# A change to a kernel

A Trainium2 kernel in raw Bass. Each change is traced through the code before it is run; then its result is given, and at the end why.

## The inputs

From the reference program:

~~~python
D_MODEL = 2048
BATCH = 1
SEQ = 512
DEPTH = 1
DEC_BATCH = 8
DEC_SEQ = 1
PAST_LEN = 4096
PAGE_SIZE = 128
D_MIX = D_MODEL
LRU_WIDTH = D_MIX // 2
LRU_HEADS = 8
LRU_BLOCK = LRU_WIDTH // LRU_HEADS
LRU_C = 8.0
CONV_W = 4
GDN_HEADS = 8
GDN_DK = 128
GDN_DV = (D_MIX - LRU_WIDTH) // GDN_HEADS
GDN_QK_WIDTH = GDN_HEADS * GDN_DK
GDN_V_WIDTH = GDN_HEADS * GDN_DV
GDN_CONV_DIM = 2 * GDN_QK_WIDTH + GDN_V_WIDTH
GDN_CHUNK = 64
IN_COLS = 2 * LRU_WIDTH + GDN_CONV_DIM + GDN_V_WIDTH + 2 * GDN_HEADS
N_MEM = 256
XA_HEADS = 4
XA_HEAD_DIM = D_MODEL // XA_HEADS
XA_WIDTH = XA_HEADS * XA_HEAD_DIM
D_FF = -(-8 * D_MODEL // (3 * 256)) * 256
EPS = 1e-6
kernel_name = 'hymba_rglru_gdn_memxattn_decoder_step'
F32 = jnp.float32
~~~

The reference program's inputs, by name, type and shape:

~~~text
x_prompt: float32 [1, 512, 2048]
x_sample: float32 [8, 1, 2048]
mem_prompt: float32 [1, 256, 2048]
state_lru_conv: float32 [1, 8, 3, 1024]
state_lru_h: float32 [1, 8, 1024]
state_gdn_conv: float32 [1, 8, 3, 3072]
state_gdn_S: float32 [1, 8, 8, 128, 128]
cache_mem_k: float32 [1, 8, 256, 4, 512]
cache_mem_v: float32 [1, 8, 256, 4, 512]
norm_mix_pre: float32 [1, 2048]
norm_mix_post: float32 [1, 2048]
w_in: float32 [1, 2048, 6160]
lru_conv_w: float32 [1, 4, 1024]
lru_conv_b: float32 [1, 1024]
lru_gate_x_w: float32 [1, 8, 128, 128]
lru_gate_x_b: float32 [1, 1024]
lru_gate_a_w: float32 [1, 8, 128, 128]
lru_gate_a_b: float32 [1, 1024]
lru_lambda: float32 [1, 1024]
gdn_conv_w: float32 [1, 4, 3072]
gdn_A_log: float32 [1, 8]
gdn_dt_bias: float32 [1, 8]
gdn_norm_w: float32 [1, 128]
w_out: float32 [1, 2048, 2048]
norm_xa_pre: float32 [1, 2048]
norm_xa_post: float32 [1, 2048]
norm_mem: float32 [1, 2048]
xa_wq: float32 [1, 2048, 2048]
xa_wk: float32 [1, 2048, 2048]
xa_wv: float32 [1, 2048, 2048]
xa_wo: float32 [1, 2048, 2048]
norm_ffn_pre: float32 [1, 2048]
norm_ffn_post: float32 [1, 2048]
ffn_w_gate: float32 [1, 2048, 5632]
ffn_w_up: float32 [1, 2048, 5632]
ffn_w_down: float32 [1, 5632, 2048]
~~~

## The kernel

This version passes the check below. Parts that the changes do not touch are left out, as marked.

~~~python
from contextlib import ExitStack
import itertools
import concourse.bass as bass
from concourse import mybir
from concourse.alu_op_type import AluOpType as ALU
ACT = mybir.ActivationFunctionType
AX_X = mybir.AxisListType.X
F32 = mybir.dt.float32
F32R = mybir.dt.float32r
P = 128
EPS = 1e-6
KS = 4
COLS = 256
RAW = 4
SPLIT = 2
class Gemm:
    def __init__(self, name, sources, iters, blocks, slabs, chunks, high, low, memory=False, tokens=None):
# ... lines 18 to 20 left out
        self.per_slab, self.width = (KS // 2, COLS * 2) if memory else (KS, COLS)
# ... lines 22 to 31 left out
    def acc(self, j):
        return (self.block0 + j) % 2
# ... lines 34 to 39 left out
def build(nc, i, o):
    D = i["w_out"].shape[2]
# ... lines 42 to 44 left out
    HALF = T // 2
    NC = D // P
# ... lines 47 to 53 left out
    MT = M // P
# ... lines 55 to 62 left out
    norm_names = ["norm_mix_pre", "norm_mix_post", "norm_xa_pre", "norm_xa_post", "norm_mem", "norm_ffn_pre", "norm_ffn_post"]
# ... lines 64 to 70 left out
    with ExitStack() as ctx:
# ... lines 72 to 97 left out
        def sem(name):
            name = IN_SEQUENCE.get(name, (name, 0))[0]
            if name not in sems:
                sems[name] = ctx.enter_context(nc.semaphore(name))
            return sems[name]
        ident = sb("ident", [P, P])
# ... lines 104 to 107 left out
        ssq, ms, root, rstd_rows = (small[:, k] for k in range(4))
        row_groups = [(0, MT), (MT, MT + TT + 1)]
        CH = NC * T * 4
# ... lines 111 to 116 left out
        XH, XL, H0, H1, M0, W0 = (arena0 + k * CH for k in range(6))
        GROUP = [slice(SEQ // 2, T), slice(0, SEQ // 2)]
        GN = [T - SEQ // 2, SEQ // 2]
# ... lines 120 to 122 left out
        def at(name, shape, dt, offset):
            return nc.alloc_sbuf_tensor_at(name, shape, dt, offset=offset)
        xpad = at("xpad", [P, 2, PADDED], F32, CONV)
        conved = at("conved", [P, CONVED], F32, CONVED0)
        conv_state = at("conv_state", [P, CC, B * (TAPS - 1)], F32, STATE0)
        h0 = at("h0", [P, LC, B], F32, HZERO0)
        edge = at("edge", [P, CC, EDGE], F32, EDGE0)
        w_raw = at("w_raw", [P, RAW, KS, COLS], F32, W0)
        w_high = at("w_high", [P, SPLIT, KS, COLS], F32R, W0 + RAW * SLAB)
        w_low = at("w_low", [P, SPLIT, KS, COLS], F32R, W0 + (RAW + SPLIT) * SLAB)
        x_high = at("x_high", [P, NC, T], F32R, XH)
        x_low = at("x_low", [P, NC, T], F32R, XL)
        mem_high = at("mem_high", [P, NC, M], F32R, H0)
        mem_low = at("mem_low", [P, NC, M], F32R, H0 + NC * M * 4)
        x_rows = at("x_rows", [P, TT, D], F32, H1)
        mem_rows = at("mem_rows", [P, MT, D], F32, M0)
        xs_rows = at("xs_rows", [P, D], F32, M0)
        kv_out = at("kv_out", [P, 2, MT, 2 * COLS], F32, M0 + D * 4)
        assert 2 * MT * 2 * COLS <= D
# ... lines 142 to 147 stand in the diff
        lx = at("lx", [P, LC * T], F32, M0)
        gy = at("gy", [P, LC * T], F32, M0 + CH // 2)
        qkv = at("qkv", [P, GC * T], F32, H0)
        z = at("z", [P, H * T], F32, H0 + GC * T * 4)
        edge_rows = at("edge_rows", [P, CC * P], F32, M0)
        HT = H * T * 4
        CHUNK = T * 4
        lru_w = at("lru_w", [P, 2, LC, P], F32, H0)
        gate_a = at("gate_a", [P, LC, T], F32, H0 + LC * CHUNK)
        gate_x = at("gate_x", [P, LC, T], F32, H0 + 2 * LC * CHUNK)
        lru_a = at("lru_a", [P, LC, T], F32, H0 + GC * CHUNK)
        assert 2 * LC * P * 4 <= LC * CHUNK and GC == 3 * LC
        HG = H // 2
        GT = HG * P * 4
        top = [XH]
        def more(name, shape, dt=F32):
# ... lines 164 to 174 left out
        assert top[0] <= XH + HALF_X
        top[0] = XH + HALF_X
        half_t, inv_t, inv = (tiles(n) for n in ("half_t", "inv_t", "inv"))
        S = tiles("S")
# ... lines 179 to 212 left out
        sp = [more(f"softplus{k}", [P, SPW]) for k in range(6)]
# ... lines 214 to 311 left out
        q_high = [at("q_high0", [P, NC, GN[0]], F32R, H1), at("q_high1", [P, NC, GN[1]], F32R, XH)]
        q_low = [at(f"q_low{g}", [P, NC, GN[g]], F32R, at0 + NC * GN[g] * 4) for g, at0 in enumerate((H1, XH))]
# ... lines 314 to 316 left out
        SCALE = float(D // XH_) ** -0.5
# ... lines 318 to 321 left out
        x0_high, x0_low = (at(n, [P, NC, GN[0]], F32R, XH + k * NC * GN[0] * 4) for k, n in enumerate(("x0_high", "x0_low")))
        RING0 = XH + 2 * NC * GN[0] * 4
# ... lines 324 to 348 left out
        ps = ctx.enter_context(nc.psum_tensor("ps", [P, 8, 512], F32))
        def cols(w, it, j, blocks, col0, k0, kn, width=COLS):
            rows = w[0].rearrange("(k p) n -> p k n", p=P)
            return rows[:, k0:k0 + kn, bass.ds(it * (blocks * width) + (col0 + j * width), width)]
# ... lines 353 to 360 left out
        def beta_g(it, j, s):
            c = IN_COLS - 2 * H
            rows = i["w_in"][0].rearrange("(k p) n -> p k n", p=P)[:, s * KS:(s + 1) * KS]
            return [(slice(0, H), rows[:, :, c:c + H]), (slice(32, 32 + H), rows[:, :, c + H:c + 2 * H])]
# ... lines 365 to 387 left out
        first_gemm, last_gemm = gemms[0], gemms[-1]
# ... lines 389 to 436 left out
        row_tiles = ([(mem_rows[:, t, :], P, norm_mem_row) for t in range(MT)]
                     + [(x_rows[:, t, :], P, norm_x_row) for t in range(TT)] + [(xs_rows[:], B, norm_x_row)])
        turns = []
        for t, (rows, n, _) in enumerate(row_tiles):
# ... lines 441 to 449 left out
        def turn_bank(k):
            return 1 + 2 * (k % TURN_BANKS)
# ... lines 452 to 461 left out
        LEVEL = {"tensor": (["half_ready"], ["inv_ready"], ["inv_t_ready"]), "vector": (["half"], [], ["inv_t"]), "scalar": ([], ["inv"], [])}
# ... lines 463 to 466 left out
        def in_order(e):
# ... lines 468 to 470 left out
            for n in range(TT):
                more_chunks = n + 1 < TT
                for l in levels[1:]:
                    ahead, turned, behind = LEVEL[e]
                    out += [(f"{k}{l}", n) for k in ahead + (turned if l >= 2 else [])]
# ... lines 476 to 493 left out
        def free_banks(g, p):
            return 4 - g.acc(p // SL) * 4
# ... lines 496 to 534 left out
        def gemm_convolved(engine, split, g, after_block, first, second, beside=None):
# ... lines 536 to 556 left out
        def _(pool):
            pool.memset(ones[:], 1.0).then_inc(sem("consts"), 1)
            pool.memset(ident[:], 0.0).then_inc(sem("consts"), 1)
            pool.memset(xpad[:, :, 0:TAPS - 1], 0.0).then_inc(sem("consts"), 1)
            pool.wait_ge(sem("consts"), 2)
            pool.affine_select(out=ident[:], in_=ident[:], compare_op=ALU.not_equal, fill=1.0, base=0,
# ... lines 563 to 565 left out
            for g, name in ((g_wk, "p_mem_k"), (g_wv, "p_mem_v")):
                out = o[name][0, 0].rearrange("(t p) h d -> p t (h d)", p=P)
                def store(it):
                    for j in range(g.blocks):
                        pool.wait_ge(sem("acc_taken"), g.block(it, j) + 1)
                        pool.dma_start(out[:, :, bass.ds((it * g.blocks + j) * g.width, g.width)],
                                       kv_out[:, g.acc(j)]).then_inc(sem(f"kv_stored{g.acc(j)}"), 16)
# ... lines 573 to 598 left out
            for k, n in enumerate(("gdn_A_log", "gdn_dt_bias")):
                pool.dma_start(row_par[:, k, :], i[n].to_broadcast([P, H])).then_inc(sem("row_par_loaded"), 16)
# ... lines 601 to 611 left out
            def per_head(t, n, g):
                return t[:, n * H + g * HG:n * H + (g + 1) * HG].rearrange("p (h a) -> p h a", a=1).to_broadcast([P, HG, P])
            up, low = (t[:].rearrange("p (a j) -> p a j", a=1).to_broadcast([P, HG, P]) for t in (upper, lower))
# ... lines 615 to 651 left out
            def normed(n):
                pool.wait_ge(*after("o_inverse", 1))
                v = qkv[:].rearrange("p (c t) -> p c t", t=T)[:, 2 * H:3 * H, n * P:(n + 1) * P]
                r = o_root[:].rearrange("p (h n) -> p h n", n=TT)[:, :, n:n + 1].to_broadcast([P, H, P])
# ... lines 656 to 682 left out
            def load_query(b):
                pool.dma_start(q_wide[b % 2][:], q_mid[b:b + 1, :].to_broadcast([P, D])).then_inc(sem(f"q_wide{b % 2}"), 16)
# ... lines 685 to 747 left out
                    pool.wait_ge(sem("out_added"), c)
                    pool.tensor_tensor(ssum[:], ssum[:], sq[:, c % 2], ALU.add).then_inc(sem("out_added"), 1)
            pool.wait_ge(sem("x_last"), 16 * 2)
            for c in range(NC // 2):
                pool.wait_ge(sem("post_last"), c + 1)
                pool.tensor_tensor(last(c), last(c), ffn_out[:, c], ALU.add).then_inc(sem("x_new_first"), 1)
            pool.wait_ge(sem("stored"), 16 * (6 + 2 + 2))
        @block_.sync
        def _(sp):
            def load(g, it, jj):
                if g.name != first_gemm.name or type(it) is not int or it * g.blocks * g.slabs + jj >= RAW:
                    sp.wait_ge(sem("w_low_ready"), g.slab(it, jj) - (RAW - 1))
                parts = g.sources(it, jj // g.slabs, jj % g.slabs)
                kn = min(g.per_slab, g.chunks - jj % g.slabs * g.per_slab)
                for where, source in parts:
                    sp.dma_start(g.slab_of(w_raw, (g.slab0 + jj) % RAW)[:, 0:kn, where],
# ... lines 764 to 770 stand in the diff
                v = v.rearrange("(r p) -> r p", p=P) if len(v.shape) == 1 else v.rearrange("j (c p) -> j c p", p=P)
                if len(v.shape) == 3:
                    for j in range(TAPS):
                        m = n // TAPS
                        sp.dma_start(par_rows[r + j * m:r + (j + 1) * m, tile, :], v[j]).then_inc(sem("par_loaded"), 16)
                else:
                    sp.dma_start(par_rows[r:r + n, tile, :], v).then_inc(sem("par_loaded"), 16)
            for c0, cn, src in ((0, W, "state_lru_conv"), (W, QKV, "state_gdn_conv")):
                sp.dma_start(state_rows[0:B * (TAPS - 1), c0:c0 + cn],
                             i[src][0].rearrange("b j n -> (b j) n")).then_inc(sem("par_loaded"), 16)
            sp.dma_start(h0_rows[0:B, :], i["state_lru_h"][0]).then_inc(sem("par_loaded"), 16)
# ... lines 782 to 788 stand in the diff
                    sp.wait_ge(sem("slab_used"), g_out[0].slab0)
                    for b in range(B):
                        sp.dma_start(s_S[:, b * H:(b + 1) * H, :], i["state_gdn_S"][0, b].rearrange("h k v -> k h v")).then_inc(sem(f"s_S_loaded{b // 4}"), 16)
                    for b in range(B):
                        sp.wait_ge(sem("s_S_new"), (b + 1) * H // 4)
                        sp.dma_start(o["s_gdn_S"][0, b].rearrange("h k v -> k h v"), s_S[:, b * H:(b + 1) * H, :]).then_inc(sem("s_S_stored"), 16)
                    sp.wait_ge(sem("s_S_stored"), 16 * B)
                if g.name == g_ly.name:
                    sp.wait_ge(sem("slab_used"), g_lx.slab0)
                    for k, n in enumerate(("lru_gate_a_w", "lru_gate_x_w")):
                        sp.dma_start(lru_w[:, k], i[n][0].rearrange("h i j -> i h j")).then_inc(sem("lru_w_loaded"), 16)
                def loads(it, g=g):
                    for jj in range(g.blocks * g.slabs):
                        load(g, it, jj)
                if g.name == first_gemm.name:
                    for jj in range(RAW, g.blocks * g.slabs):
                        load(g, 0, jj)
                loop(sp, 1 if g.name == first_gemm.name else 0, g.iters, loads)
            gate_rows, up_rows, down_rows = (i[n][0].rearrange("(k p) n -> p k n", p=P) for n in ("ffn_w_gate", "ffn_w_up", "ffn_w_down"))
            def load_up(u, k):
                n = 4 * u + k
                if type(n) is not int or n >= 4:
                    sp.wait_ge(sem("w_low"), n - 3)
                for half, rows in enumerate((up_rows, gate_rows)):
                    sp.dma_start(raw[k][:].rearrange("p a (b m) c -> p (a b) m c", m=2)[:, :, half],
                                 rows[:, KS * k:KS * (k + 1), bass.ds(u * P, P)]).then_inc(sem(f"raw_loaded{k}"), 16)
# ... lines 815 to 854 left out
                sp.wait_ge(*after("y_copied", (q + 1) * (TT + 1)))
                d = slice(q * 512, (q + 1) * 512)
                sp.dma_start(o["y_prompt"][0, :, d].rearrange("(t p) d -> p t d", p=P), y_rows[:, :, d]).then_inc(sem("y_stored"), 16)
                sp.dma_start(o["y_sample"][:, 0, d], ys_rows[0:B, d]).then_inc(sem("y_stored"), 16)
            sp.wait_ge(sem("y_stored"), 16 * 8)
        @block_.scalar
        def _(act):
            def row_squares(tiles):
                for t in tiles:
                    rows, n, _ = row_tiles[t]
                    act.wait_ge(sem(f"rows{t}"), 16)
                    if t:
                        act.wait_ge(sem("row_squares"), t)
                    act.activation(squares_out[0:n], rows[0:n], ACT.Square, accum_out=ssq[0:n, t:t + 1]).then_inc(sem("row_squares"), 1)
            def row_root(k):
                act.wait_ge(sem("row_means"), k + 1)
# ... lines 871 to 878 stand in the diff
                if not (g.name == first_gemm.name and type(it) is int and it * g.blocks * g.slabs + jj < SPLIT):
                    act.wait_ge(sem("slab_used"), g.slab(it, jj) - (SPLIT - 1))
                act.activation(w_high[:, slot], w_raw[:, (g.slab0 + jj) % RAW], ACT.Copy).then_inc(sem("w_high_ready"), 1)
            def turn_high(n):
                for k in n:
                    t, c, per, rows, to = turns[k]
                    act.wait_ge(sem("turned"), k + 1)
                    act.activation(to[0], ps[:, turn_bank(k), 0:per * rows].rearrange("p (c t) -> p c t", c=per),
                                   ACT.Copy).then_inc(sem("turn_high"), 1)
# ... lines 888 to 893 stand in the diff
                def body(it, end=False):
                    for j in range(g.blocks):
                        for s in range(g.slabs if peel and type(it) is int and j == 0 else SPLIT, g.slabs + SPLIT):
                            if s == g.slabs and end and j == g.blocks - 1:
                                break
                            if taken and s == g.slabs + SPLIT - 1:
                                taken(it, j)
                            split_high(g, it, j * g.slabs + s)
                        (final if final and end and j == g.blocks - 1 else rest)(it, j)
                if peel:
                    body(0)
                loop(act, peel, g.iters - last, body)
                if last:
                    body(g.iters - 1, True)
            def acc_ready(g, it, j):
                act.wait_ge(sem("slab_used"), g.slab(it, (j + 1) * g.slabs - 1) + 1)
                return g.acc(j) * 4
            def take_kv(g):
                def evacuate(it, j):
# ... lines 913 to 920 stand in the diff
                def body(it):
                    for j in range(g.blocks):
                        for s in range(SPLIT, g.slabs + SPLIT):
                            split_high(g, it, j * g.slabs + s)
                            if g.name == first_gemm.name:
                                n = (it * g.blocks + j) * g.slabs + s - SPLIT
                                if n in SQUARES_AT:
                                    row_squares([SQUARES_AT[n]])
                                if n == ROOT_AT:
                                    row_root(1)
                        take_kv(g)(it, j)
                if g.name == first_gemm.name:
                    for it in range(g.iters):
                        body(it)
                else:
                    loop(act, 0, g.iters, body)
            gemm_kv(g_wk)
            act.wait_ge(sem("row_squares"), len(row_tiles))
# ... lines 939 to 942 left out
            def take_convolved(g, func, out, c0):
                def pad(m):
                    def evacuate(it, j):
# ... lines 946 to 948 left out
                        first = type(it) is int and c0 == 0 and it == 0 and j == 0
                        if not first:
                            act.wait_ge(sem("convolved"), done - 1)
                        acc = ps[:, b + 2 * m:b + 2 * m + 2, 0:HALF]
                        x = xpad[:, m]
                        windows = x[:, S0:PADDED].rearrange("p (b j) -> p b j", j=TAPS)
                        act.activation(x[:, TAPS - 1:TAPS - 1 + HALF], acc[:, 0], ACT.Copy)
                        act.activation(x[:, TAPS - 1 + HALF:S0], acc[:, 1, 0:SEQ - HALF], ACT.Copy)
                        act.activation(windows[:, :, TAPS - 1], acc[:, 1, SEQ - HALF:HALF], ACT.Copy)
                        act.activation(windows[:, :, 0:TAPS - 1],
                                       conv_state[:, bass.ds(done, 1), :].rearrange("p a (b j) -> p (a b) j", b=B), ACT.Copy)
                        ins = act.activation(edge[:, bass.ds(done, 1), :].rearrange("p a e -> p (a e)"),
                                             acc[:, 1, HALF - EDGE:HALF], ACT.Copy)
# ... lines 962 to 993 left out
            def lru_gates(p):
                if p == 0:
                    act.wait_ge(*after("lam_abs", 1))
                    act.activation(lam[1][:], lam[1][:], ACT.Exp, scale=-1.0).then_inc(sem("lam_exp"), 1)
# ... lines 998 to 1009 left out
            def lru_roots(it, j, q):
                if type(it) is int and it == 0:
# ... lines 1012 to 1016 left out
                    elif k < 4:
                        act.activation(gate_a[:, e], gate_a[:, e], ACT.Tanh, scale=-0.5).then_inc(sem("lru_tanh"), 1)
# ... lines 1019 to 1021 left out
            def activated(it, j):
                if type(it) is int and it == 1 and j == 1:
# ... lines 1024 to 1027 left out
            def heads_beside(p):
# ... lines 1029 to 1033 left out
                if p == 2:
                    act.wait_ge(*after("sp_abs", 1))
                    act.activation(sp[1][:], sp[1][:], ACT.Exp, scale=-1.0).then_inc(sem("sp_exp"), 1)
# ... lines 1037 to 1065 left out
            def sample_diagonal(u):
# ... lines 1067 to 1070 left out
                for m in range(SD):
                    ins = act.activation(s_diag[u % 2][:, m], s_rows[:, 0], ACT.Copy, scale=ident[:, SD * u + m:SD * u + m + 1])
                ins.then_inc(sem("s_diag"), 1)
            def sample_decay(u):
                for m in range(SD * u, SD * u + SD):
                    ins = act.activation(s_S[:, m], s_S[:, m], ACT.Copy, scale=s_bg[:, 1, m:m + 1])
# ... lines 1077 to 1079 left out
            def by_head(dst, k, scale, n, g):
                for h in range(HG):
                    m = n * H + g * HG + h
                    ins = act.activation(dst[g][:, h], ps[:, k, h * P:(h + 1) * P], ACT.Copy, scale=scale[:, m:m + 1])
# ... lines 1084 to 1092 left out
            def decays(n):
                for g in range(2):
                    act.wait_ge(*step("distance", g, n))
                    act.activation(decay[g][:], decay[g][:], ACT.Exp, scale=-1.0).then_inc(chunk_sem("decay", g), 1)
# ... lines 1097 to 1151 left out
            def state(n):
                for g in range(2):
                    act.wait_ge(*step("v_new_ready", g, n))
                    act.activation(vb[n % 2][g][:], bank(4 * g), ACT.Copy, scale=-1.0).then_inc(chunk_sem("v_new", g), 1)
# ... lines 1156 to 1196 left out
            def take_branch(g, j):
                b = acc_ready(g_out[g], 0, j)
                acc = ps[:, b:b + 2, 0:GN[g]]
                if g * DB + j:
                    act.wait_ge(sem("post_added"), g * DB + j)
                act.activation(post_sq[:, :, 0:GN[g]], acc, ACT.Square).then_inc(sem("post_squared"), 1)
                act.activation(branch[g][:, 2 * j:2 * j + 2], acc, ACT.Copy).then_inc(sem("acc_taken"), 1)
# ... lines 1204 to 1212 left out
            def new_high(g, c):
                w = NORM["norm_xa_pre"] + c
                act.wait_ge(sem("x_new"), g * NC + c + 1)
                act.activation(q_high[g][:, c], xt[:, c, GROUP[g]], ACT.Copy, scale=par[:, w:w + 1]).then_inc(sem("norm_high"), 1)
# ... lines 1217 to 1232 left out
            for p in range(SLABS):
# ... lines 1234 to 1238 left out
                if piece(p - 1, 5) is not None:
# ... lines 1240 to 1242 left out
            for p in range(SLABS):
# ... lines 1244 to 1248 left out
                if piece(p - 1, 7) is not None:
# ... lines 1250 to 1261 left out
            def exponentials(h, t):
# ... lines 1263 to 1266 left out
                act.activation(probs[h % 2][:, t], ps[:, h % 2 * 2 + t // 2, t % 2 * M:(t % 2 + 1) * M], ACT.Exp, bias=stats[:, 0, n:n + 1],
                               scale=SCALE, accum_out=stats[:, 1, n:n + 1]).then_inc(sem("exponentials"), 1)
# ... lines 1269 to 1292 left out
            def take_o(k, j):
                g = O_GROUP[k]
                b = acc_ready(g_o[k], 0, j)
                acc = ps[:, b:b + 2, 0:GN[g]]
                act.wait_ge(sem("post_added"), (2 + k) * DB + j)
                act.activation(post_sq[:, :, 0:GN[g]], acc, ACT.Square).then_inc(sem("post_squared"), 1)
                if g:
                    ins = act.activation(xa_out[:, 2 * j:2 * j + 2, GROUP[g]], acc, ACT.Copy)
                else:
                    for m in range(2):
                        w = NORM["norm_xa_post"] + 2 * j + m
                        ins = act.activation(xa_out[:, 2 * j + m, GROUP[g]], acc[:, m], ACT.Copy, scale=par[:, w:w + 1])
                ins.then_inc(sem("acc_taken"), 1)
            def sample_exponentials():
                act.wait_ge(*after("s_max", 1))
                act.activation(s_probs[0:B * XH_], ps[0:B * XH_, 2, 0:M], ACT.Exp, bias=s_stats[0:B * XH_, 1:2], scale=SCALE,
# ... lines 1309 to 1360 left out
            def high_of_raw(n, k):
                act.wait_ge(sem(f"raw_loaded{k}"), 32 * ((n - k) // 4 + 1) if type(n) is int else (n - k) * 8 + 32)
# ... lines 1363 to 1376 left out
            def pre_normed(kp):
# ... lines 1378 to 1386 left out
                for k in range(2):
                    c = NORM["norm_ffn_pre"] + 2 * kp + k
                    ins = act.activation(xn[kp % 2][:, 2 * k:2 * k + 2].rearrange("p a t -> p (a t)"), x[:, k], ACT.Copy, scale=par[:, c:c + 1])
# ... lines 1390 to 1470 left out
            for k in range(4 * (TT + 1)):
                q, t = k // (TT + 1), k % (TT + 1)
                rows, y = (P, y_rows[:, t]) if t < TT else (B, ys_rows[0:B])
                act.wait_ge(*after("y_turned", k + 1))
                act.activation(y[:, q * 512:(q + 1) * 512], ps[0:rows, k % 6, :], ACT.Copy).then_inc(sem("y_copied"), 1)
        @block_.vector
        def _(dve):
# ... lines 1478 to 1484 left out
                NS = B * (TAPS - 1)
                dve.wait_ge(*after("small_turned", 2))
                dve.tensor_copy(conv_state[:, 0:LC, :], ps[:, 3, 0:LC * NS].rearrange("p (c s) -> p c s", s=NS))
                dve.tensor_copy(h0[:], ps[:, 3, LC * NS:LC * NS + LC * B].rearrange("p (c b) -> p c b", b=B)).then_inc(sem("small_copied"), 1)
                for k in range(2):
                    dve.wait_ge(*after("small_turned", 3 + k))
                    c = LC + k * GC // 2
                    dve.tensor_copy(conv_state[:, c:c + GC // 2, :],
                                    ps[:, 5 + 2 * k, 0:GC // 2 * NS].rearrange("p (c s) -> p c s", s=NS)).then_inc(sem("small_copied"), 1)
            def row_rstd(k):
                a, b = row_groups[k]
                dve.wait_ge(sem("row_squares"), b)
                dve.tensor_scalar(ms[:, a:b], ssq[:, a:b], 1.0 / D, EPS, ALU.mult, ALU.add).then_inc(sem("row_means"), 1)
                dve.wait_ge(sem("row_roots"), k + 1)
                dve.reciprocal(rstd_rows[:, a:b], root[:, a:b]).then_inc(sem("row_rstd"), 1)
                dve.wait_ge(sem("row_rstd"), k + 1)
# ... lines 1501 to 1507 stand in the diff
                for k in n:
                    t, c, per, rows, to = turns[k]
# ... lines 1510 to 1517 stand in the diff
                dve.wait_ge(sem("w_high_ready"), g.slab(it, jj) + 1)
                dve.tensor_tensor(w_low[:, slot], w_raw[:, (g.slab0 + jj) % RAW], w_high[:, slot].bitcast(F32),
                                  ALU.subtract).then_inc(sem("w_low_ready"), 1)
            def gemm(g, evacuate, peel=0):
                last = g.name in (last_gemm.name, g_z.name)
                taken, rest = evacuate if type(evacuate) is tuple else (None, evacuate)
                def body(it, end=False):
                    for j in range(g.blocks):
                        for s in range(g.slabs if peel and type(it) is int and j == 0 else SPLIT, g.slabs + SPLIT):
                            if s == g.slabs and end and j == g.blocks - 1:
                                break
                            if taken and s == g.slabs + SPLIT - 1:
                                taken(it, j)
                            split_low(g, it, j * g.slabs + s)
                        rest(it, j)
                if peel:
# ... lines 1534 to 1539 left out
            def convolve(g, c0, w0, wn, bias):
                def half(m):
                    def evacuate(it, j):
# ... lines 1543 to 1548 left out
                        if not (type(it) is int and it == 0 and j == 0 and m == 0 and c0 == 0):
# ... lines 1550 to 1553 left out
                        if bias is None:
# ... lines 1555 to 1569 left out
                dve.wait_ge(sem("dve_chain"), chain[0])
            def softplus_log(t):
                x, y, d, q, q2, pl = (v[:] for v in t)
                link(dve.tensor_scalar(d, y, 2.0, None, ALU.add))
                link(dve.reciprocal(q, d))
                link(dve.tensor_tensor(q, q, y, ALU.mult))
                link(dve.tensor_tensor(q2, q, q, ALU.mult))
                link(dve.tensor_scalar(pl, q2, 1.0 / 17, None, ALU.mult))
                for k in range(15, 1, -2):
                    link(dve.scalar_tensor_tensor(pl, pl, 1.0 / k, q2, ALU.add, ALU.mult))
                link(dve.scalar_tensor_tensor(pl, pl, 1.0, q, ALU.add, ALU.mult))
                link(dve.tensor_scalar(x, x, 0.0, None, ALU.max))
                link(dve.scalar_tensor_tensor(x, pl, 2.0, x, ALU.mult, ALU.add))
            def gemm_beside(g, beside, last=False):
                for p in range(ONE):
                    if not last or p + SPLIT < ONE:
                        split_low(g, 0, p + SPLIT)
# ... lines 1587 to 1592 stand in the diff
                    k = n * g_wk.slabs + s - SPLIT
                    if k == ROOT_AT:
                        row_rstd(1)
                    if k in SCALE_AT:
                        row_scale([SCALE_AT[k]])
            small_copies()
            turn_low(range(mem_turns, len(turns)))
            gemm(g_wv, nothing)
            gemm_convolved(dve, split_low, g_lx, *convolve(g_lx, 0, CONV0, LC, MISC["lru_conv_b"]))
            def lru_logs(p):
                if p == 0:
                    x, y, d, q, q2, pl = (v[:] for v in lam)
                    link(dve.tensor_scalar(x, par[:, MISC["lru_lambda"]:MISC["lru_lambda"] + LC], -1.0, None, ALU.mult))
                    link(dve.tensor_scalar(q, x, -1.0, None, ALU.mult))
                    dve.tensor_tensor(y, x, q, ALU.max).then_inc(sem("lam_abs"), 1)
                if p == 1:
                    dve.wait_ge(*after("lam_exp", 1))
# ... lines 1610 to 1621 left out
            def lru_scan(it, j, q):
                if type(it) is not int:
# ... lines 1624 to 1650 left out
            def heads_beside(p):
# ... lines 1652 to 1664 left out
                if p == 1:
                    x, y, d, q, q2, pl = (t[:] for t in sp)
                    dve.wait_ge(sem("row_par_loaded"), 32)
                    link(dve.tensor_tensor(heads, bg[:, :, 32:32 + H],
                                           row_par[:, 1].rearrange("p (a h) -> p a h", a=1).to_broadcast([P, TT + 1, H]), ALU.add))
                    link(dve.tensor_scalar(q, x, -1.0, None, ALU.mult))
                    dve.tensor_tensor(y, x, q, ALU.max).then_inc(sem("sp_abs"), 1)
                if p == 3:
                    dve.wait_ge(*after("sp_exp", 2))
                    softplus_log(sp)
                    dve.scalar_tensor_tensor(gate[:].rearrange("p (n h) -> p n h", h=H), heads, -1.0,
                                             row_par[:, 0].rearrange("p (a h) -> p a h", a=1).to_broadcast([P, TT + 1, H]),
# ... lines 1677 to 1685 left out
                if p == 14:
                    for k, t in enumerate((beta, gate)):
                        v = t[0:B, TT * H:(TT + 1) * H].rearrange("p (a h) -> p a h", a=1).to_broadcast([B, B, H])
                        e = ident[0:B, 0:B].rearrange("p (b a) -> p b a", a=1).to_broadcast([B, B, H])
# ... lines 1690 to 1702 left out
            def samples_start():
# ... lines 1704 to 1709 left out
                dve.tensor_reduce(s_fold[:], ident[:].rearrange("p (q r) -> p r q", r=QUARTER)[:, 0:2 * H, :], AX_X, ALU.add)
# ... lines 1711 to 1759 left out
            def wide(t, n, g):
                return t[:, bass.ds(n * H + g * HG, HG)].rearrange("p (h a) -> p h a", a=1).to_broadcast([P, HG, P])
            def bank(k):
                return ps[:, k, :].rearrange("p (h j) -> p h j", h=HG)
            eye = ident[:].rearrange("p (a j) -> p a j", a=1).to_broadcast([P, HG, P])
            mask = [blocks_mask[:, l].rearrange("p (a j) -> p a j", a=1).to_broadcast([P, HG, P]) for l in levels]
            pairs = pair_mask[:].rearrange("p (a j) -> p a j", a=1).to_broadcast([P, HG, P])
# ... lines 1767 to 1862 left out
            def last_normed(g):
# ... lines 1864 to 1870 left out
                dve.tensor_tensor(v, v, r.rearrange("p (h a) -> p h a", a=1).to_broadcast([P, HG, P]), ALU.mult).then_inc(sem(f"last_{g}"), 1)
# ... lines 1872 to 1954 left out
            def scale_q(g, j):
                dve.wait_ge(sem("slab_used"), g_q[g].slab(0, (j + 1) * SL - 1) + 1)
                b = g_q[g].acc(j) * 4
                r = xsum[:, GROUP[g]].rearrange("p (a t) -> p a t", a=1).to_broadcast([P, 2, GN[g]])
# ... lines 1959 to 1975 left out
            for p in range(SLABS):
# ... lines 1977 to 1986 left out
                if piece(p, 5) is not None:
                    new_chunk(0, piece(p, 5))
                if piece(p - 2, 5) is not None:
                    new_low(0, piece(p - 2, 5))
            for p in range(SLABS):
# ... lines 1992 to 2004 left out
                if piece(p, 7) is not None:
                    new_chunk(1, piece(p, 7))
                if piece(p - 2, 7) is not None:
# ... lines 2008 to 2076 left out
            def sample_spread(c):
# ... lines 2078 to 2080 left out
                for b in range(B):
                    p = ps[:, 3, c * R + b * XH_:c * R + (b + 1) * XH_].rearrange("p (h a) -> p h a", a=1).to_broadcast([P, XH_, B])
                    e = eye_b[:, b:b + 1, :].to_broadcast([P, XH_, B])
# ... lines 2084 to 2150 left out
            def slab_step(n, k, low=True, ahead=True, tile=None, loaded=None):
                a, t = raw[(k + 1) % 4], w_sums[(k + 1) % 2]
                tile = k if tile is None else tile
# ... lines 2154 to 2156 left out
                if ahead:
                    m = n + 1
                    if loaded is None:
                        loaded = (n - k) * 8 + (32 if k < 3 else 64) if type(n) is not int else 32 * (m // 4 + 1)
                    dve.wait_ge(sem(f"raw_loaded{(k + 1) % 4}"), loaded)
                    if type(n) is not int or n > 0:
                        dve.wait_ge(sem("w_low"), n)
                    dve.tensor_tensor(t[:, 0:2].rearrange("p s a c -> p a s c"), a[:, :, 0:1].to_broadcast([P, 2, 2, P]), a[:, :, 1:3],
# ... lines 2165 to 2181 left out
            def post_normed(kp):
                x = xa_out[:, 2 * kp:2 * kp + 2, GROUP[0]]
                r = ssum[:, GROUP[0]].rearrange("p (a t) -> p a t", a=1).to_broadcast([P, 2, GN[0]])
# ... lines 2185 to 2232 left out
            def combine(n):
                dve.wait_ge(sem("done"), 6 * n + 3)
                dve.wait_ge(sem("first_copied"), n + 1)
                dve.tensor_tensor(prods[:, 0:7:6], ps[:, 1:3, 0:HALF], prods[:, 4:5].to_broadcast([P, 2, HALF]), ALU.add).then_inc(sem("combined"), 1)
# ... lines 2237 to 2241 left out
                dve.tensor_tensor(prods[:, 3:5], ps[:, 4:5, 0:HALF].to_broadcast([P, 2, HALF]), prods[:, 5:7], ALU.add).then_inc(sem("combined"), 1)
                dve.wait_ge(sem("w_used"), 4 * n + 4)
                if type(n) is int and n == 0:
# ... lines 2245 to 2249 left out
            def scale(u):
                dve.wait_ge(sem("combined"), 4 * u + 4)
                v = prods[:, 0:4].rearrange("p (c h) t -> p c (h t)", c=2)
                dve.tensor_tensor(v, v, xsum[:].rearrange("p (a t) -> p a t", a=1).to_broadcast([P, 2, T]), ALU.mult).then_inc(sem("scaled"), 1)
            def hidden(u, k, stored):
                dve.wait_ge(sem("gated"), u + 1)
                if stored is not None:
# ... lines 2257 to 2265 left out
            def up_unit(u, parity, stored):
                scale(u - 1)
# ... lines 2268 to 2293 left out
            scale(FF - 2)
# ... lines 2295 to 2300 left out
            scale(FF - 1)
# ... lines 2302 to 2312 left out
            dve.wait_ge(sem("out_taken"), len(UNITS))
            r = ps[:, 6:8, 0:HALF]
            link(dve.reciprocal(r, two(ssum[:])))
            for c in range(NC):
                w = NORM["norm_ffn_post"] + c
                dve.scalar_tensor_tensor(two(ffn_out[:, c]), two(ffn_out[:, c]), par[:, w:w + 1], r, ALU.mult, ALU.mult).then_inc(sem("post_last"), 1)
            dve.wait_ge(sem("x_last"), 16 * 2)
            for c in range(NC // 2, NC):
                dve.wait_ge(sem("post_last"), c + 1)
                dve.tensor_tensor(last(c), last(c), ffn_out[:, c], ALU.add).then_inc(sem("x_new_second"), 1)
        @block_.tensor
        def _(pe):
            pe.wait_ge(sem("consts"), 4)
            def turn(tiles):
                for k in tiles:
                    t, c, per, n, to = turns[k]
                    pe.wait_ge(sem("rows_scaled"), t + 1)
# ... lines 2330 to 2336 stand in the diff
                for k in range(3):
                    ins = pe.transpose(ps[:, 1, k * P:k * P + PAR_ROWS[k]], par_rows[0:PAR_ROWS[k], k, :], ident[0:PAR_ROWS[k], 0:PAR_ROWS[k]])
                ins.then_inc(sem("small_turned"), 1)
                NS = B * (TAPS - 1)
                for c in range(LC):
                    pe.transpose(ps[:, 3, c * NS:(c + 1) * NS], state_rows[0:NS, c * P:(c + 1) * P], ident[0:NS, 0:NS])
                for c in range(LC):
                    ins = pe.transpose(ps[:, 3, LC * NS + c * B:LC * NS + (c + 1) * B], h0_rows[0:B, c * P:(c + 1) * P], ident[0:B, 0:B])
                ins.then_inc(sem("small_turned"), 1)
                for k in range(2):
                    for c in range(GC // 2):
                        cc = LC + k * GC // 2 + c
                        ins = pe.transpose(ps[:, 5 + 2 * k, c * NS:(c + 1) * NS], state_rows[0:NS, cc * P:(cc + 1) * P], ident[0:NS, 0:NS])
                    ins.then_inc(sem("small_turned"), 1)
                pe.wait_ge(sem("small_copied"), 4)
            turn(range(mem_turns))
            pe.wait_ge(sem("turn_low"), mem_turns)
            def gemm(g, m_chunks=2, beside=None):
                def body(it):
                    for j in range(g.blocks):
                        if beside:
                            beside((it * g.blocks + j) * SL, None)
                        first = type(it) is int and g.block(it, j) < 2
                        if not first:
                            pe.wait_ge(sem("acc_taken"), g.block(it, j) - 1)
                        b = g.acc(j) * 4
                        for s in range(g.slabs):
# ... lines 2364 to 2366 left out
                            for k in range(min(g.per_slab, g.chunks - s * g.per_slab)):
                                c = s * g.per_slab + k
                                for m in range(m_chunks):
                                    for n, (w, x) in enumerate(((w_high, g.high), (w_high, g.low), (w_low, g.high))):
                                        flags = dict(start=(c == 0 and n == 0), stop=(c == g.chunks - 1 and n == 2))
                                        wk = w[:, slot, k, m * P:(m + 1) * P]
                                        if g.memory:
                                            ins = pe.matmul(ps[:, b + 2 * m, 0:g.width], x[:, c, m * P:(m + 1) * P], g.slab_of(w, slot)[:, k], **flags)
# ... lines 2375 to 2383 left out
                peel = g.name == first_gemm.name
# ... lines 2385 to 2394 left out
            def lru_gates(p, k):
                if k is None and p:
# ... lines 2397 to 2412 left out
            def heads_beside(p, k):
                b = free_banks(g_z, p)
                if k is None:
# ... lines 2416 to 2422 left out
                if (p, k) == (0, KS - 1):
                    pe.wait_ge(sem("acc_taken"), g_z.block0)
                    pe.wait_ge(*after("lru_scanned", 2))
                    for n in range(TT):
                        pe.transpose(ps[:, b + 2, n * 40:(n + 1) * 40], bg_rows[0:40, n * P:(n + 1) * P], ident[0:40, 0:40])
                    pe.transpose(ps[0:B, b + 2, TT * 40:TT * 40 + 40], bg_rows[0:40, SEQ:T], ident[0:40, 0:40]).then_inc(sem("bg_turned"), 1)
                    for m in range(2):
                        for q in range(4):
                            ins = pe.transpose(ps[0:B + 1, b + m, q * P:(q + 1) * P], hx[:, 4 * m + q, SEQ - 1:T], ident[:])
                        ins.then_inc(sem("h_turned"), 1)
                if p in (1, 2) and k == KS - 1:
                    for n in range(4 * (p - 1), 4 * p):
# ... lines 2435 to 2438 left out
                        for q in range(4):
                            ins = pe.transpose(ps[0:EDGE, b + (n + 3) % 4, q * P:(q + 1) * P], edge[:, 4 * n + q, :], ident[:])
# ... lines 2441 to 2459 left out
                for c in WIDE.get((p, k), ()):
# ... lines 2461 to 2467 left out
                    for h in range(2):
                        r = quarter(c, h)
                        ins = pe.matmul(ps[:, b + c % 2 * 2 + h, 0:HALF], ident[r, r.start + c:r.start + c + 1].to_broadcast([QUARTER, P]), l2_root[r],
# ... lines 2471 to 2525 left out
            def k_turn(n):
                for g in range(2):
# ... lines 2528 to 2530 left out
                    for h, c in heads(g):
                        ins = pe.transpose(ps[:, 4 * g + first_bank("k_rows", n), c], column(H + g * HG + h, n), ident[:])
# ... lines 2533 to 2542 left out
            def v_turn(n):
                for g in range(2):
                    if n:
                        pe.wait_ge(*step("qk", g, n))
                    for h, c in heads(g):
                        ins = pe.transpose(ps[:, 4 * g + first_bank("v_rows", n), c], column(2 * H + g * HG + h, n), ident[:])
                    ins.then_inc(chunk_sem("v_turned", g), 1)
            def first_level(n):
                for g in range(2):
                    pe.wait_ge(*step("v_rows" if n else "inner", g, n))
                    for h, c in heads(g):
                        ins = pe.transpose(ps[:, 4 * g + first_bank("half", n), c], inner[n % 2][g][:, h], ident[:])
                    ins.then_inc(chunk_sem("half_ready0", g), 1)
            def solved(n):
                for l in levels[1:]:
                    for g in range(2):
# ... lines 2559 to 2564 left out
                        if l >= 2:
                            pe.wait_ge(*(step(f"inv{l - 1}", g, n) if l >= 3 else step("less", g, n)))
                            for h, c in heads(g):
                                ins = pe.transpose(ps[:, 4 * g + 2, c], inv_t[g][:, h], ident[:])
# ... lines 2569 to 2618 left out
            def o_turn(n, g):
                for h, c in heads(g):
                    ins = pe.transpose(ps[:, 4 * g + 3, c], column(2 * H + g * HG + h, n), ident[:])
# ... lines 2622 to 2652 left out
            for n in range(TT):
                if n == 1:
# ... lines 2655 to 2657 left out
                    pe.transpose(ps[0:BH, 3, 0:P], s_new[:], ident[:])
                    pe.transpose(ps[0:BH, 3, P:2 * P], s_k[:], ident[:]).then_inc(sem("s_rows_ready"), 1)
# ... lines 2660 to 2666 left out
            def group_summed(acc, bank, g, name):
                for k in range(2):
                    ins = pe.matmul(ps[:, bank, 0:GN[g]], ones[:], acc[:, k, 0:GN[g]], start=k == 0, stop=k == 1)
                ins.then_inc(sem(name), 1)
            def x_turn(k):
                t, b = x_order[k // 4], k % 4
                rows, n, per = (x_rows2[:, t], P, 4) if t < TT else (xs_rows2[0:B], B, NC)
# ... lines 2674 to 2676 left out
                for q in range(per):
                    ins = pe.transpose(ps[:, b + b // 2 * 2 + 2, q * n:(q + 1) * n], rows[:, (b * per + q) * P:(b * per + q + 1) * P], ident[0:n, 0:n])
                ins.then_inc(sem("x_turned"), 1)
            def slab(g, p, ready=None):
# ... lines 2681 to 2683 left out
                if ready is not None:
                    pe.wait_ge(*ready)
                slot, b = (g.slab0 + p) % SPLIT, g.acc(p // SL) * 4
# ... lines 2687 to 2693 left out
            def query_turn(k):
# ... lines 2695 to 2697 left out
                for q in range(4):
                    ins = pe.transpose(ps[0:B, 2 + k % 2 * 4, q * P:(q + 1) * P], q_t[0][:, 4 * k + q, GN[0] - B:GN[0]], ident[:])
                ins.then_inc(sem("qs_turned"), 1)
            def key_turn(k):
# ... lines 2702 to 2706 left out
                for q in range(2):
                    for m in range(MT):
                        c = 2 * k + q
                        ins = pe.transpose(ps[:, 2 + k % 2 * 4, q * M + m * P:q * M + (m + 1) * P], kv_rows[:, m, c * P:(c + 1) * P], ident[:])
# ... lines 2711 to 2759 left out
            for h in range(XH_):
# ... lines 2761 to 2763 left out
                for t in range(TT):
                    for m in range(MT):
                        ins = pe.transpose(ps[:, 4 + t // 2, (t % 2 * MT + m) * P:(t % 2 * MT + m + 1) * P], probs[h % 2][:, t, m * P:(m + 1) * P], ident[:])
# ... lines 2767 to 2785 left out
            for p in range(SLABS):
                slab(g_o[0], p, ready=(sem("pv_low"), KS * (p + 1)) if p < SL else None)
                if p == 9:
                    pe.wait_ge(sem("s_scored"), B * MT)
                    for m in range(MT):
                        ins = pe.transpose(ps[0:R, 2, m * P:(m + 1) * P], s_scores[:, m, :], ident[:])
                    ins.then_inc(sem("s_turned"), 1)
                if p == 13:
                    pe.wait_ge(*after("s_probs", 1))
                    for m in range(MT):
                        ins = pe.transpose(ps[:, 3, m * R:(m + 1) * R], s_probs[0:R, m * P:(m + 1) * P], ident[0:R, 0:R])
# ... lines 2797 to 2802 left out
                if p == VALUED + 1:
                    pe.wait_ge(*after("os_rows", 1))
                    for c in range(NC):
                        ins = pe.transpose(ps[:, 2, c * B:(c + 1) * B], os_rows[0:B, c * P:(c + 1) * P], ident[0:B, 0:B])
# ... lines 2807 to 2859 left out
            def down_unit(p, w, n0, b, fresh=False):
                c0, cn = PARTS[p]
                if type(w) is int and w < 2:
# ... lines 2863 to 2895 left out
            for k in range(4 * (TT + 1)):
                q, t = k // (TT + 1), k % (TT + 1)
                rows = P if t < TT else B
# ... lines 2899 to 2903 left out
                for c in range(4):
                    ins = pe.transpose(ps[0:rows, k % 6, c * P:(c + 1) * P], last(4 * q + c)[:, t * P:t * P + rows], ident[:])
# ... lines 2906 to 2923 left out
    ins = {n: nc.dram_tensor(f"in_{n}", a.shape, mb.dt.from_np(a.dtype), kind="ExternalInput").ap()
           for n, a in ((n, arrays[f"in_{n}"]) for n in inputs)}
# ... lines 2926 to 2929 left out
~~~

## The check

Each version is built for the chip and then run in the instruction-level simulator with its race detector on. The run must end, and the outputs must be finite and agree with the reference within bounds. A version can fail by a data race, a semaphore race, a deadlock, NaN or inf, wrong values, a read of memory that it has not written, or a refusal by the build. The simulator fills memory that was never written with NaN and refuses most reads of bytes that still belong to an earlier tile.

## Change 1, to the kernel above

~~~diff
--- before.py
+++ after.py
@@ -142,6 +142,7 @@
         norm_mem_row = at("norm_mem_row", [P, D], F32, M0 + 2 * D * 4)
         norm_x_row = at("norm_x_row", [P, D], F32, M0 + 3 * D * 4)
         squares_out = at("squares_out", [P, D], F32, XH)
+        mem_scaled = at("mem_scaled", [P, MT, D], F32, XH + D * 4)
         state_rows = at("state_rows", [P, CC * P], F32, XL)
         h0_rows = at("h0_rows", [P, W], F32, XL + CC * P * 4)
         par_rows = at("par_rows", [P, 3, P], F32, XL + CC * P * 4 + W * 4)
@@ -764,7 +765,8 @@
                                  source).then_inc(sem(f"w_loaded{(g.slab0 + jj) % RAW}"), 32 // len(parts))
             for t in range(MT):
                 sp.dma_start(mem_rows[:, t, :], i["mem_prompt"][0, t * P:(t + 1) * P, :]).then_inc(sem(f"rows{t}"), 16)
-            sp.dma_start(norm_mem_row[:], i["norm_mem"].to_broadcast([P, D])).then_inc(sem("norm_rows0"), 16)
+                if t == 0:
+                    sp.dma_start(norm_mem_row[:], i["norm_mem"].to_broadcast([P, D])).then_inc(sem("norm_rows0"), 16)
             for jj in range(RAW):
                 load(first_gemm, 0, jj)
             for tile, r, n, v in params:
@@ -782,7 +784,8 @@
             sp.dma_start(norm_x_row[:], i["norm_mix_pre"].to_broadcast([P, D])).then_inc(sem("norm_rows1"), 16)
             for t in range(TT):
                 sp.dma_start(x_rows[:, t, :], i["x_prompt"][0, t * P:(t + 1) * P, :]).then_inc(sem(f"rows{MT + t}"), 16)
-            sp.wait_ge(sem("turned"), NC // 4)
+            sp.wait_ge(sem("row_squares"), 1)
+            sp.wait_ge(sem("rows_scaled"), 1)
             sp.dma_start(xs_rows[0:B, :], i["x_sample"][:, 0, :]).then_inc(sem(f"rows{MT + TT}"), 16)
             for g in gemms:
                 if g.name == g_out[0].name:
@@ -871,8 +874,7 @@
                 a, b = row_groups[k]
                 act.activation(root[:, a:b], ms[:, a:b], ACT.Sqrt).then_inc(sem("row_roots"), 1)
             act.wait_ge(sem("ssq_clear"), 1)
-            row_squares(range(0, MT))
-            row_root(0)
+            row_squares(range(0, MT - 1))
             def split_high(g, it, jj):
                 slot = (g.slab0 + jj) % SPLIT
                 act.wait_ge(sem(f"w_loaded{(g.slab0 + jj) % RAW}"), g.loads(it, jj) * 32)
@@ -888,6 +890,8 @@
             turn_high(range(0, mem_turns))
             split_high(first_gemm, 0, 0)
             split_high(first_gemm, 0, 1)
+            row_squares(range(MT - 1, MT))
+            row_root(0)
             def gemm(g, evacuate, peel=0, final=None):
                 last = g.name in (last_gemm.name, g_z.name)
                 taken, rest = evacuate if type(evacuate) is tuple else (None, evacuate)
@@ -913,8 +917,10 @@
                     b = acc_ready(g, it, j)
                     if not (g.name == first_gemm.name and type(it) is int and it == 0):
                         act.wait_ge(sem(f"kv_stored{g.acc(j)}"), (it + g.block0 // 2) * 16)
+                    if g.name == first_gemm.name and type(it) is int and it == 0:
+                        act.wait_ge(sem("row_rstd"), 1)
                     for m in range(MT):
-                        ins = act.activation(kv_out[:, g.acc(j), m], ps[:, b + 2 * m, 0:g.width], ACT.Copy)
+                        ins = act.activation(kv_out[:, g.acc(j), m], ps[:, b + 2 * m, 0:g.width], ACT.Copy, scale=rstd_rows[:, m:m + 1])
                     ins.then_inc(sem("acc_taken"), 1)
                 return evacuate
             def gemm_kv(g):
@@ -1501,7 +1507,7 @@
             def row_scale(tiles):
                 for t in tiles:
                     rows, n, w = row_tiles[t]
-                    dve.wait_ge(sem("norm_rows0" if t < MT else "norm_rows1"), 16)
+                    dve.wait_ge(sem("norm_rows1"), 16)
                     dve.scalar_tensor_tensor(rows[0:n], rows[0:n], rstd_rows[0:n, t:t + 1], w[0:n],
                                              ALU.mult, ALU.mult).then_inc(sem("rows_scaled"), 1)
             def turn_low(n):
@@ -1510,8 +1516,10 @@
                     dve.wait_ge(sem("turn_high"), k + 1)
                     dve.tensor_tensor(to[1], ps[:, turn_bank(k), 0:per * rows].rearrange("p (c t) -> p c t", c=per),
                                       to[0].bitcast(F32), ALU.subtract).then_inc(sem("turn_low"), 1)
-            row_rstd(0)
-            row_scale(range(MT))
+            dve.wait_ge(sem("norm_rows0"), 16)
+            for t in range(MT):
+                dve.wait_ge(sem(f"rows{t}"), 16)
+                dve.tensor_tensor(mem_scaled[:, t], mem_rows[:, t], norm_mem_row[:], ALU.mult).then_inc(sem("rows_scaled"), 1)
             turn_low(range(0, mem_turns))
             def split_low(g, it, jj):
                 slot = (g.slab0 + jj) % SPLIT
@@ -1587,6 +1595,7 @@
                     beside(p)
             split_low(first_gemm, 0, 0)
             split_low(first_gemm, 0, 1)
+            row_rstd(0)
             for n in range(g_wk.iters * g_wk.blocks):
                 for s in range(SPLIT, g_wk.slabs + SPLIT):
                     split_low(g_wk, 0, n * g_wk.slabs + s)
@@ -2330,7 +2339,7 @@
                     if k >= TURN_BANKS:
                         pe.wait_ge(sem("turn_low"), k - TURN_BANKS + 1)
                     for q in range(per):
-                        ins = pe.transpose(ps[:, turn_bank(k), q * n:(q + 1) * n], row_tiles[t][0][0:n, (c + q) * P:(c + q + 1) * P], ident[0:n, 0:n])
+                        ins = pe.transpose(ps[:, turn_bank(k), q * n:(q + 1) * n], (mem_scaled[:, t] if t < MT else row_tiles[t][0])[0:n, (c + q) * P:(c + q + 1) * P], ident[0:n, 0:n])
                     ins.then_inc(sem("turned"), 1)
             def turn_small():
                 pe.wait_ge(sem("par_loaded"), 16 * (len(params) + 2 * (TAPS - 1) + 3))
~~~

### Trace

1. Hunks in order.
 - Layout: a new `mem_scaled` [P, MT, D] at `XH + D * 4`.
 - SP: the `norm_mem_row` load moves between the two `mem_rows` loads.
 - SP: the guard before the `xs_rows` load changes from `turned` >= NC//4 to `row_squares` >= 1 and `rows_scaled` >= 1.
 - ACT: only tile 0 is squared first; tile 1 and `row_root(0)` move after two `split_high` calls.
 - ACT `take_kv`: a `row_rstd` wait, and `scale=rstd_rows[:, m:m + 1]`.
 - DVE `row_scale`: always waits on `norm_rows1`.
 - DVE: the in-place memory scaling becomes a product into `mem_scaled`; `row_rstd(0)` moves after two `split_low` calls.
 - PE `turn`: reads `mem_scaled[:, t]` when t < MT.

2. Sizes. D = 2048, NC = 16, MT = 256/128 = 2, T = 512 + 8 = 520, TT = 4, B = 8, CH = 16*520*4 = 33280 bytes. `squares_out` is XH+0..8192. `mem_scaled` is XH+8192..24576, inside the CH bytes before XL. `state_rows`, `h0_rows` and `par_rows` start at XL and are not touched. `mem_high` and `mem_low` take 32768 bytes at H0. The new buffer meets neither the squares scratch nor the turned memory.

3. Does `x_high`, also at XH, overwrite `mem_scaled` too early? `turn_high` writes it for k >= mem_turns after `act.wait_ge(sem("turned"), k + 1)`. PE issues `turn(range(mem_turns))` before every x turn, and the PSUM page of the Trainium skill says TensorE matmuls start and complete in program order, the transposes being matmuls. The memory reads are over by then. The DVE writes precede those reads through `rows_scaled`. Other buffers placed at XH by `more` lie partly in unseen lines; `x_high` covers this whole range, so the printed lines show no earlier user.

4. First writes of `mem_scaled`: DVE waits `norm_rows0` >= 16, then `rows0` >= 16, multiplies `mem_rows[:, 0]` by `norm_mem_row[:]`, and increments `rows_scaled` to 1; `rows1` and t=1 bring it to 2. PE waits `rows_scaled` >= t + 1 before the transposes of tile t. Slice [0:n] has n = P for memory, [P, D] indexed up to column 2047. Both DVE inputs are fp32 SBUF starting at partition 0, so there is no quadrant hazard.

5. `xs_rows` sits at M0, the bytes of `mem_rows[:, 0]`. Who still reads them when SP stores the sample rows? The readers are now ACT Square of t=0 and the DVE product of t=0. Their completions are `row_squares` = 1 and `rows_scaled` = 1, exactly the two new waits. PE no longer reads `mem_rows`, so dropping `turned` loses nothing here. ACT alone increments `row_squares`, and t=1 waits `row_squares` >= 1 first; DVE alone increments `rows_scaled`, in FIFO order. Neither threshold can be met by a different increment. The three `mem_rows`/`norm_mem_row` loads are complete where it matters, since tile 0's load was awaited by both readers.

6. Did the `turned` wait also shield later SP loads? The next ones are weight slabs through `load`, guarded by `w_low_ready` and placed at W0; `lru_w` and `s_S` have their own `slab_used` waits. None relies on it.

7. `kv_out` begins at M0 + 8192 and is 2*2*512*4 = 8192 bytes: precisely `mem_rows[:, 1]`. Tile 1 is now squared late, so is it still raw and intact? DVE no longer scales in place, so it is raw. The first `kv_out` write follows `act.wait_ge(sem("row_rstd"), 1)`, which follows `row_means`, which follows `row_squares` >= 2. So the square has completed. The DVE product of tile 1 is ordered through `rows_scaled`, the PE transposes and then `slab_used` in `acc_ready`. Both readers are closed.

8. Deadlock by hand.
 - ACT: square 0, memory `turn_high`s, `split_high` 0 and 1, square 1, then `row_root(0)` waiting on `row_means` >= 1.
 - DVE: two products, memory `turn_low`s, `split_low` 0 and 1, then `row_rstd(0)` waiting on `row_squares` >= b = 2.
 - PE: past its first wait on `consts`, turns need only `rows_scaled` and `turn_low`.

 `turn_high` needs `turned`, which needs the products, which need only DMAs. `split_low` needs `w_high_ready` 1 and 2, which ACT issues before square 1. `row_rstd(0)` gets 2 squares, gives `row_means` = 1, ACT gives `row_roots` = 1, DVE gives `row_rstd` = 1. ACT continues to `split_high` 2, whose `slab_used` >= 1 comes from PE using slab 0. No cycle. SP reaches weight loads 0 to 3 before its new waits, so splits 0 and 1 are fed.

9. Counters for the later group: `row_rstd(1)` uses columns 2..6, waits `row_squares` >= 7 and `row_roots` >= 2, and raises `row_rstd` to 2. The order of groups 0 then 1 is kept, on ACT by `row_root(0)` before `ROOT_AT`, on DVE by `row_rstd(0)` before the loop. The first `SQUARES_AT` tile still waits `row_squares` >= t with tile 1 already issued.

10. `row_scale` now only waits `norm_rows1`. The call over `range(MT)` is removed; the remaining printed call is through `SCALE_AT`. Its table is in left-out lines, but the removed call already handled the memory tiles, and `rows_scaled` counted t + 1 in order, so the table begins at MT.

11. Algebra. In the memory branch the matmul has `x[:, c, m * P:(m + 1) * P]` as its stationary operand, so PSUM partitions are the tokens of tile m. A per-partition scale of `rstd_rows[:, m:m + 1]` is therefore the right row factor: sum over c of mem*norm*w, then times rstd. `norm_mem` still enters along D before the transpose. It is applied once to each tile of both `g_wk` and `g_wv`, since `take_kv` is generic and the scale is unconditional. The call for `g_wv` stands in left-out lines. High/low splitting is relative, so the unnormalised size costs no precision.

12. Visibility of the scale: for it = 0, both j wait on `row_rstd` >= 1. For `g_wk` at it = 1 and for all of `g_wv`, ACT has already passed that wait, and columns 0 and 1 are never rewritten by group 1. The operand is [P, 1] fp32 SBUF, which the ScalarE page allows as a per-partition scale with a PSUM input. The `kv_stored` waits for buffer reuse are unchanged.

13. PSUM: turn banks, the `turn_low` gate and the accumulators keep their waits; `pe.wait_ge(sem("turn_low"), mem_turns)` still precedes the first gemm. Moving `row_rstd` and the squares adds no PSUM access.

14. Weighing: no fault found. The riskiest new access is the late square of tile 1 against `kv_out` on the same bytes, closed by `act.wait_ge(sem("row_rstd"), 1)`; next is `xs_rows` over tile 0, closed by the two SP waits. What remains uncertain is unseen users of XH. The forecast is that the version passes.

Verdict before the run: it passes the check (chance of passing: 90 in 100).

### Result

The version passed the check.

## Why change 1 passed

A near version failed with a data race:

~~~text
RaceCondition: Single-core race (core 0)
WRITE(xs_rows_63) without proper synchronization with prior op READ(mem_rows_62) which is Activation instruction #1, but this WRITE is only synchronized with Activation instructions through #0. The current op is SDMA packets on HWDGE queue of SP (qSPDynamicHW) engines 0,1,2,3,4,5,6,7 (#35 on engine 0).
Prior Instruction I-2213 : ACT Activation wait:S[rows0]>=16 out=[dt.float32@squares_out_67_set:[[2048, 128], [1, 2048]], dt.float32@small_set:[[32, 128], [1, 1]]] in=[dt.float32@mem_rows_62_set:[[4096, 128], [1, 2048]], 0, 1, 0] func=ActivationFunctionType.Square  update:S[row_squares]++1
[cut]
~~~

From that version to this one:

~~~diff
--- before.py
+++ after.py
@@ -785,5 +785,6 @@
             for t in range(TT):
                 sp.dma_start(x_rows[:, t, :], i["x_prompt"][0, t * P:(t + 1) * P, :]).then_inc(sem(f"rows{MT + t}"), 16)
-            sp.wait_ge(sem("turned"), NC // 4)
+            sp.wait_ge(sem("row_squares"), 1)
+            sp.wait_ge(sem("rows_scaled"), 1)
             sp.dma_start(xs_rows[0:B, :], i["x_sample"][:, 0, :]).then_inc(sem(f"rows{MT + TT}"), 16)
             for g in gemms:
~~~

The change stops scaling the memory rows in place. In the passing kernel the store into `xs_rows`, which lies at `M0` over `mem_rows[:, 0]`, needed only `turned`. Those transposes read rows that DVE had scaled after `row_rstd(0)`, which waited on `row_squares`, so `turned` also implied that the Square had finished.

Now DVE writes `mem_scaled` with no wait on the squares, so `turned` proves the product and the transposes but says nothing about ACT. The near version kept `sp.wait_ge(sem("turned"), NC // 4)`. Its message names the pair: the SP DMA's write of `xs_rows` against the Square that waits on `rows0` and reads `mem_rows`. Here `row_squares` >= 1 covers that reader and `rows_scaled` >= 1 covers the DVE product; PE no longer reads `mem_rows`. That is every reader of tile 0. The rule, from the message and the code, is that an overwrite must be ordered after each reader.

The late Square of tile 1 shares its bytes with `kv_out`. It is held by `act.wait_ge(sem("row_rstd"), 1)`, since `row_rstd(0)` waits on `row_squares` >= 2. The DVE product of that tile is ordered through `rows_scaled`, the transposes and `slab_used`.

The trace in hindsight. The forecast was right. Step 5 decided it: it listed both remaining readers of tile 0 and matched each to one of the new waits. Step 7 closed the other overlap, with `kv_out` recounted at 8192 bytes starting at `M0` + 8192, exactly tile 1. Step 10 rested on the unprinted `SCALE_AT` table, step 3 on unseen users of `XH`, and step 11 on the unprinted ACT call for `g_wv`. The pass shows no fault from these in the simulator; it settles nothing about the chip.

To carry over. When an in-place step becomes out of place and loses a dependency, recheck each later overwrite of the source buffer: a wait that covered all readers through that dependency may now cover only some, so list every reader and the wait that orders it.
